# A change to a kernel

A Trainium2 kernel in raw Bass. Each change is traced through the code before it is run; then its result is given, and at the end why.

## The inputs

From the reference program:

~~~python
D_MODEL = 1024
BATCH = 1
SEQ = 512
DEPTH = 1
EPS = 1e-6
MLA_HEADS = 8
MLA_Q_LORA = 256
MLA_KV_LORA = 256
MLA_NOPE = 64
MLA_ROPE = 32
MLA_V = 64
MLA_QK = MLA_NOPE + MLA_ROPE
MLA_W = MLA_HEADS * MLA_V
ROPE_THETA = 10000.0
Q_BLOCK = 128
DN_HEADS = 8
DN_DK = 64
DN_DV = 64
DN_KW = DN_HEADS * DN_DK
DN_VW = DN_HEADS * DN_DV
DN_CONV = 5
DN_CHUNK = 64
MEM_TOKENS = 256
MEM_HEADS = 4
MEM_HD = 128
MEM_W = MEM_HEADS * MEM_HD
N_BRANCH = 3
D_FF = -(-8 * D_MODEL // (3 * 256)) * 256
IN_SIZES = (MLA_Q_LORA, MLA_KV_LORA, MLA_ROPE,
            DN_KW, DN_KW, DN_VW, DN_VW,
            2 * DN_HEADS, 2 * DN_HEADS,
            MEM_W,
            N_BRANCH * D_MODEL)
IN_COLS = sum(IN_SIZES)
kernel_name = "hybrid_mla_gdn_mem_encoder"
_drawn_inputs = setup_inputs
def setup_inputs(seed: int = 0) -> dict:
    key = jax.random.key(seed)
    ks = iter(jax.random.split(key, 40))
    f32 = jnp.float32
    nrm = lambda shape, fan_in: jax.random.normal(next(ks), shape, f32) * (fan_in ** -0.5)
    gain = lambda shape: 1.0 + 0.02 * jax.random.normal(next(ks), shape, f32)
    L = DEPTH
    x = jax.random.normal(next(ks), (BATCH, SEQ, D_MODEL), f32)
    mem = jax.random.normal(next(ks), (BATCH, MEM_TOKENS, D_MODEL), f32)
    positions = (jnp.arange(SEQ, dtype=jnp.int32)[None, :]
                 + jax.random.randint(next(ks), (BATCH, 1), 0, 4096, dtype=jnp.int32))
    a_log = jnp.log(jax.random.uniform(next(ks), (L, 2, DN_HEADS), f32, 1.0, 16.0))
    dt = jnp.exp(jax.random.uniform(next(ks), (L, 2, DN_HEADS), f32,
                                    float(np.log(1e-3)), float(np.log(1e-1))))
    dt_bias = dt + jnp.log(-jnp.expm1(-dt))
    return {
        "x": x,
        "mem": mem,
        "positions": positions,
        "norm_mix": gain((L, D_MODEL)),
        "w_in": nrm((L, D_MODEL, IN_COLS), D_MODEL),
        "mla_q_norm": gain((L, MLA_Q_LORA)),
        "mla_w_uq": nrm((L, MLA_Q_LORA, MLA_HEADS * MLA_QK), MLA_Q_LORA),
        "mla_kv_norm": gain((L, MLA_KV_LORA)),
        "mla_w_ukv": nrm((L, MLA_KV_LORA, MLA_HEADS * (MLA_NOPE + MLA_V)), MLA_KV_LORA),
        "dn_conv": nrm((L, DN_CONV, 2 * DN_KW + DN_VW), DN_CONV),
        "dn_a_log": a_log,
        "dn_dt_bias": dt_bias,
        "dn_out_norm": gain((L, DN_DV)),
        "mem_norm": gain((L, D_MODEL)),
        "mem_w_kv": nrm((L, D_MODEL, 2 * MEM_W), D_MODEL),
        "w_branch_mla": nrm((L, MLA_W, D_MODEL), MLA_W),
        "w_branch_dn": nrm((L, DN_VW, D_MODEL), DN_VW),
        "w_branch_mem": nrm((L, MEM_W, D_MODEL), MEM_W),
        "w_out": nrm((L, D_MODEL, D_MODEL), D_MODEL),
        "norm_ffn": gain((L, D_MODEL)),
        "ffn_w_gate_up": nrm((L, D_MODEL, 2 * D_FF), D_MODEL),
        "ffn_w_down": nrm((L, D_FF, D_MODEL), D_FF),
        "final_norm": gain((D_MODEL,)),
    }
def setup_inputs(seed=0):
    import zlib
    import numpy as np
    out = dict(_drawn_inputs(seed))
    spreads = {}
    factors = {'norm_mix': 4.131,
     'mla_q_norm': 21.451,
     'mla_kv_norm': 23.465,
     'dn_out_norm': 24.93,
     'mem_norm': 29.369,
     'norm_ffn': 13.97,
     'final_norm': 22.575}
    for name, (base, spread) in spreads.items():
        noise = np.random.default_rng([zlib.crc32(name.encode()), seed]).standard_normal(out[name].shape)
        drawn = base * np.exp(spread * noise) if base else spread * noise
        out[name] = __import__('jax').numpy.asarray(drawn.astype(out[name].dtype))
    for name, factor in factors.items():
        out[name] = (out[name] * factor).astype(out[name].dtype)
    return out
~~~

## The kernel

This version passes the check below. Parts that the changes do not touch are left out, as marked.

~~~python
from contextlib import ExitStack
import concourse.bass as bass
from concourse import mybir
import numpy as np
F32 = mybir.dt.float32
F32R = mybir.dt.float32r
BF16 = mybir.dt.bfloat16
I32 = mybir.dt.int32
ALU = mybir.AluOpType
ACT = mybir.ActivationFunctionType
AX = mybir.AxisListType
P = 128
SEQ, D = 512, 1024
NT, KD = SEQ // P, D // P
MEM = 256
NM = MEM // P
EPS = 1e-6
H, NOPE, ROPE, DV = 8, 64, 32, 64
# ... lines 19 to 24 left out
D_FF = 2816
NF = D_FF // P
LEVELS = 7
CHUNKS = SEQ // 64
BLOCK = 16
# ... lines 30 to 36 left out
PI_B = float(np.float32(round((TWO_PI - PI_A) * 2 ** 19) / 2 ** 19))
PI_C = float(np.float32(TWO_PI - PI_A - PI_B))
# ... lines 39 to 44 stand in the diff
    i = np.arange(P)
    row, col = i[:, None], i[None, :]
# ... lines 47 to 61 left out
def weight_blocks(w_in, w_uq, w_ukv, w_mem, w_br, w_out, w_gu, w_dn):
    def rows(w, c0, n, k0=0, k=KD):
        return w[k0 * P:(k0 + k) * P, c0:c0 + n].rearrange("(k p) n -> p k n", p=P)
# ... lines 65 to 77 stand in the diff
        out.append((("z", i), [rows(w_in, C_Z + 256 * i, 256)], KD, 256))
    for c in range(4):
        for b in range(3):
            out.append((("gate", c, b), [rows(w_in, C_GATE + b * D + 256 * c, 256)], KD, 256))
# ... lines 82 to 93 left out
def psum_uses():
    uses, count, ring = {}, [0] * 8, {}
    def use(key, bank):
        uses[key] = (bank, count[bank])
        count[bank] += 1
    def turn(key, banks):
        n = ring.get(banks, 0)
        ring[banks] = n + 1
        use(key, banks[n % len(banks)])
    low, high, every = (0, 1, 2, 3), (4, 5, 6, 7), tuple(range(8))
# ... lines 104 to 106 left out
    use(("vec2",), 5)
    for ct in range(CT):
        turn(("dn", ct), low)
    for cb in range(2):
        for t in range(NT):
# ... lines 112 to 119 stand in the diff
        turn(("mq", h), low)
    turn(("gc",), high)
# ... lines 122 to 130 stand in the diff
        for n in range(NT * heads):
            turn((name, "PT", n), (4, 5))
# ... lines 133 to 185 left out
        last = g - 1
# ... lines 187 to 242 left out
def hybrid_encoder_kernel(nc, tables, x, mem, positions, norm_mix, w_in, mla_q_norm, mla_w_uq, mla_kv_norm,
# ... lines 244 to 246 left out
    blocks = weight_blocks(w_in[0], mla_w_uq[0], mla_w_ukv[0], mem_w_kv[0],
                           [w_branch_mla[0], w_branch_dn[0], w_branch_mem[0]], w_out[0],
# ... lines 249 to 255 stand in the diff
    ctx = ExitStack()
    with ctx:
# ... lines 258 to 262 left out
        def put(name, shape, dt=F32):
            size = int(np.prod(shape[1:])) * (2 if dt == BF16 else 4)
            t = at(name, shape, dt, top[0])
            top[0] += (size + 31) // 32 * 32
            return t
        KB = 1024
        ident = put("ident", [P, P])
# ... lines 270 to 280 left out
        rowsel = put("rowsel", [P, 10])
        block_fb = put("block_fb", [P, 2, 272])
        vcol = put("vcol", [P, NV])
        pos_i = put("pos_i", [P, NT], I32)
        pos_f = put("pos_f", [P, NT])
# ... lines 286 to 292 stand in the diff
        small = put("small", [P, 4, 64])
        rstd = put("rstd", [P, 64])
        alog = put("alog", [P, 16])
        dtb = put("dtb", [P, 16])
        onorm = put("onorm", [P, 1])
# ... lines 298 to 308 left out
        hT_hi = at("hT_hi", [P, KD, SEQ], F32R, hbase)
        hT_lo = at("hT_lo", [P, KD, SEQ], F32R, hbase + 16 * KB)
        v0 = hbase + 32 * KB
        assert v0 + 106 * KB <= nc.sbuf_usable_end, (v0 + 106 * KB, nc.sbuf_usable_end)
        def v(name, shape, kb, dt=F32):
            return at(name, shape, dt, v0 + int(kb * KB))
# ... lines 315 to 317 left out
        oT_mem = v("oT_mem", [P, 4, SEQ], 40)
        x_tok = v("x_tok", [P, NT, D], 56)
        square = v("square", [P, D], 48)
        table_in = v("table_in", [P, MASKS, P], 80)
        vrow = v("vrow", [NV, P], 90)
# ... lines 323 to 329 stand in the diff
        memT_lo = v("memT_lo", [P, KD, MEM], 88, F32R)
# ... lines 331 to 337 stand in the diff
        o_row = v("o_row", [P, 512], 104)
        qT = v("qT", [QK, H, SEQ], 72)
        kT = v("kT", [QK, H, SEQ], 88)
        qk_tok = v("qk_tok", [P, 2, H * QK], 24)
# ... lines 342 to 388 left out
        def sem(name):
            return ctx.enter_context(nc.semaphore(name))
# ... lines 391 to 393 left out
        w_hi_done, w_lo_done, w_part_used = sem("w_hi_done"), sem("w_lo_done"), sem("w_part_used")
        act_done, dve_done, pool_done = sem("act_done"), sem("dve_done"), sem("pool_done")
# ... lines 396 to 417 left out
        split_hi = sem("split_hi")
# ... lines 419 to 424 stand in the diff
        k_copied = sem("k_copied")
        k_placed = sem("k_placed")
        kT_ready = sem("kT_ready")
        kr_roped = sem("kr_roped")
        dg_x = sem("dg_x")
# ... lines 430 to 476 left out
        def bank(key, parts=P, cols=512):
            return psum[0:parts, uses[key][0], 0:cols]
        def claim(pe, key):
            b, n = uses[key]
            if n > 0:
                pe.wait_ge(bank_free[b], n)
        def filled(eng, key):
            b, n = uses[key]
            eng.wait_ge(bank_full[b], n + 1)
        def released(eng, key):
            b, n = uses[key]
            eng.wait_ge(bank_free[b], n + 1)
        def full(key):
            return bank_full[uses[key][0]]
        def free(key):
# ... lines 492 to 499 stand in the diff
                    "down": lambda: ("down", i[0], NT - 1) if i[1] + 4 >= NF else None}[kind]()
            if last:
                filled(eng, last)
            else:
                eng.wait_ge(w_part_used, parts_before[n] + 1)
# ... lines 505 to 507 left out
        def hi(name):
            return wview(w_hi, index[name])
        def lo(name):
            return wview(w_lo, index[name])
# ... lines 512 to 515 left out
        def f32(ap):
            return ap.bitcast(F32)
# ... lines 518 to 526 left out
        def _(sp):
            xt = x[0].rearrange("(t p) d -> t p d", p=P)
            for t in range(NT):
                sp.dma_start(x_tok[:, t, :], xt[t]).then_inc(x_landed[t], 16)
            def move_blocks():
                for g in range(NT):
                    sp.wait_ge(lt_ready, 2 * g + 2)
                    square_of = LT[g][:, :, :, :].rearrange("p u j n -> p (u j) n")
                    for k in range(P // BLOCK):
                        b = slice(BLOCK * k, BLOCK * k + BLOCK)
                        sp.dma_start(block_n[g, :, k].rearrange("h r c -> r h c"), square_of[b, :, b]).then_inc(blocks_out[g], 16)
# ... lines 538 to 543 left out
            def blocks_back(q):
                for g in (2 * q, 2 * q + 1):
                    sp.wait_ge(blocks_out[g], 16 * (P // BLOCK))
                if q > 0:
                    sp.wait_ge(inverse_out[q - 1], 16)
                sp.dma_start(block_in[:, :], block_n[2 * q:2 * q + 2].rearrange("g h k r c -> (g h k) (r c)")).then_inc(blocks_in[q], 16)
            def blocks_inverse(q):
                sp.wait_ge(inverse_ready, q + 1)
                sp.dma_start(block_x[2 * q:2 * q + 2].rearrange("g h k r c -> (g h k) (r c)"), block_in[:, :]).then_inc(inverse_out[q], 16)
                sp.wait_ge(inverse_out[q], 16)
                filled(sp, ("G", NT - 1, 1, 1))
                for g in (2 * q, 2 * q + 1):
                    sp.dma_start(Zcomp[:, g, :, :], block_x[g].rearrange("h k r c -> (k r) h c")).then_inc(inverse_in[g], 16)
            for n, (name, sources, k, width) in enumerate(blocks):
                if n == FIRST_AFTER_DN:
                    move_blocks()
                    filled(sp, ("P1", NT - 2, LEVELS - 1, 1))
                    sp.wait_ge(z0_ready, 2 * NT)
                    sp.wait_ge(zm_first, 2 * NT)
                if n == FIRST_AFTER_DN + 1:
                    filled(sp, ("P1", NT - 1, LEVELS - 1, 1))
                    sp.wait_ge(tri_ready, 8 * NT)
                if n == FIRST_AFTER_DN + 2:
# ... lines 567 to 572 stand in the diff
                dst = w_raw[n % RAW][:, 0:k * width].rearrange("p (k n) -> p k n", k=k)
                if n == 0:
                    sp.dma_start(dst[:, 0:k // 2, :], sources[0][:, 0:k // 2, :]).then_inc(first_landed, 16)
                    sp.dma_start(dst[:, k // 2:k, :], sources[0][:, k // 2:k, :]).then_inc(w_landed[0], 32)
                    continue
                for s in sources:
                    c = s.shape[2]
                    sp.dma_start(dst[:, :, at_col:at_col + c], s).then_inc(w_landed[n % RAW], 32 // len(sources))
                    at_col += c
            ot = out[0].rearrange("(t p) d -> t p d", p=P)
            for t in (0, 2, 1, 3):
                sp.wait_ge(y_ready[t], 1)
                sp.dma_start(ot[t], y_out[:, t, :]).then_inc(out_stored, 16)
            sp.wait_ge(out_stored, 16 * NT)
        @block.gpsimd
        def _(pool):
# ... lines 589 to 595 left out
            pool.tensor_tensor(w_lo[0][:, half], w_raw[0][:, half], f32(w_hi[0][:, half]), ALU.subtract).then_inc(w_lo_done, 1)
# ... lines 597 to 599 left out
            pool.dma_start(freq[:, :], tables[:, NC:NC + ROPE // 2]).then_inc(consts_landed, 16)
            pool.dma_start(rowsel[:, :], tables[:, NC + ROPE // 2:NC + ROPE // 2 + 10]).then_inc(consts_landed, 16)
            pool.dma_start(pos_i[:, :], positions[0].rearrange("(t p) -> p t", p=P)).then_inc(consts_landed, 16)
            pool.dma_start(alog[:, :], dn_a_log[0].rearrange("a b -> (a b)").partition_broadcast(P)).then_inc(consts_landed, 16)
            pool.dma_start(dtb[:, :], dn_dt_bias[0].rearrange("a b -> (a b)").partition_broadcast(P)).then_inc(consts_landed, 16)
# ... lines 605 to 608 left out
            link_n = [0]
            def link(ins):
# ... lines 611 to 630 stand in the diff
                released(pool, ("uqB", t))
                qh = qk_tok[:, t % 2, :].rearrange("p (h n) -> p h n", n=QK)[:, :, NOPE:QK]
                cb, sb = (c[:, t, :].unsqueeze(1).broadcast_to([P, H, ROPE // 2]) for c in (cos, sin))
                rotate(qh, H, cb, sb, rope_x, q_roped, t + 1)
            pool.wait_ge(rstd_dn, 1)
            pool.wait_ge(k_copied_tok, NT)
            for t in range(NT):
                kv_ = k_tok[:, t, :].rearrange("p (h n) -> p h n", n=DK)
                pool.tensor_tensor(kv_, kv_, heads(rstd[:, 32 + t * 8:32 + t * 8 + 8]), ALU.mult).then_inc(tok_ready, 1)
# ... lines 640 to 654 left out
            def join(g, p):
# ... lines 656 to 658 left out
                pool.tensor_tensor(lt, lt, dec_lo[:, p, :, :], ALU.add).then_inc(lt_ready, 1)
            blocks = block_fb[:, :, 0:BLOCK * BLOCK].rearrange("p d (i k) -> p d i k", i=BLOCK)
# ... lines 661 to 675 left out
            def join_blocks():
                link(pool.memset(block_fb[:, 0, :].rearrange("p (i s) -> p i s", s=BLOCK + 1)[:, 0:BLOCK, 0:1], 1.0))
                pool.tensor_tensor(whole, blocks[:, 0], blocks[:, 1].rearrange("p i k -> p k i"), ALU.add).then_inc(inverse_ready, 1)
# ... lines 679 to 770 left out
        def _(pe):
            def need(name):
                pe.wait_ge(w_lo_done, index[name] + 1)
            def product(o, s_hi, s_lo, m_hi, m_lo, first, last):
                pe.matmul(o, s_hi, m_hi, start=first, stop=False)
                pe.matmul(o, s_hi, m_lo, start=False, stop=False)
                return pe.matmul(o, s_lo, m_hi, start=False, stop=last)
            def by_feature(key, wname, c0, a_hi, a_lo, n=SEQ, k_n=KD, source=None, m=P):
                claim(pe, key)
                o, c1 = bank(key, m, n), c0 + m
                wh, wl = hi(wname), lo(wname)
                for k in range(k_n):
                    if source:
                        released(pe, (source, k))
                    if wname == ("dn", 0) and c0 == 0 and k == k_n // 2:
                        need(wname)
                    last = product(o, wh[:, k, c0:c1], wl[:, k, c0:c1], a_hi[:, k, 0:n], a_lo[:, k, 0:n],
                                   k == 0, k == k_n - 1)
                last.then_inc(full(key), 1)
            def by_token(key, wname, c0, c1, a_hi, a_lo, t, k_n=KD, k0=0):
                claim(pe, key)
                o = bank(key, P, c1 - c0)
                wh, wl = hi(wname), lo(wname)
                for k in range(k_n):
                    m = product(o, a_hi[:, k0 + k, t * P:(t + 1) * P], a_lo[:, k0 + k, t * P:(t + 1) * P],
                                wh[:, k, c0:c1], wl[:, k, c0:c1], k == 0, k == k_n - 1)
                m.then_inc(full(key), 1)
# ... lines 798 to 804 left out
            pe.transpose(bank(("vec",), P, V_MEM), vrow[0:V_MEM, :], ident[0:V_MEM, 0:V_MEM]).then_inc(full(("vec",)), 1)
            idle_products(14)
            for t in range(NT):
                pe.wait_ge(xs_ready, t + 1)
                for k in range(KD):
# ... lines 810 to 814 left out
                    if t == NT - 1:
                        m.then_inc(full(("hT", k)), 1)
            for i in range(6):
# ... lines 818 to 821 left out
                for j in range(2):
                    by_feature(("dn", 2 * i + j), ("dn", i), j * P, hT_hi, hT_lo,
                                   source="hT" if (i, j) == (0, 0) else None)
                    if (i, j) == (0, 0):
# ... lines 826 to 859 stand in the diff
                if i == 0:
                    released(pe, ("memT", KD - 1))
                for j in range(2):
                    by_feature(("mk", 2 * i + j), ("mkv", i), j * P, memT_hi, memT_lo, n=MEM)
# ... lines 864 to 871 left out
            m.then_inc(full(key), 1)
            key = ("gtot",)
            claim(pe, key)
# ... lines 875 to 885 stand in the diff
                def scores(n):
                    t, h = divmod(n, nh)
                    key = (name, "S", n)
                    claim(pe, key)
                    pe.matmul(bank(key, P, cols), q_of(h)[:, t * P:(t + 1) * P], k_of(h), start=True,
                              stop=True).then_inc(full(key), 1)
                def turn(n):
                    key = (name, "PT", n)
                    released(pe, (name, "S", n))
                    claim(pe, key)
                    for k in range(nk):
                        m = pe.transpose(bank(key)[:, k * P:(k + 1) * P], p_tok[:, n % 2, k * P:(k + 1) * P], ident[:, :])
                    m.then_inc(full(key), 1)
# ... lines 899 to 904 stand in the diff
                    for k in range(nk):
                        m = pe.matmul(bank(key)[:, h * width:(h + 1) * width], pT[:, n % 2, k * P:(k + 1) * P],
                                      v_of(k, h), start=(k == 0), stop=(k == nk - 1))
                    m.then_inc(full(key) if h == nh - 1 else pv_done, 1)
                def rows(t):
                    key = (name, "oT", t)
                    claim(pe, key)
                    released(pe, (name, "O", t))
                    for k in range(4):
                        m = pe.transpose(bank(key)[:, k * P:(k + 1) * P], o_row[:, k * P:(k + 1) * P], ident[:, :])
                    m.then_inc(full(key), 1)
# ... lines 916 to 942 left out
            def head_T(which, t, ready):
                pe.wait_ge(ready, t + 1)
                for g in range(2):
# ... lines 946 to 951 left out
                    m.then_inc(full(key), 1)
            def to_tokens(t, pt):
# ... lines 954 to 957 left out
                m.then_inc(full(key), 1)
            def turn_keys(k):
# ... lines 960 to 964 left out
                m.then_inc(full(key), 1)
# ... lines 966 to 989 left out
            def turn_rows():
# ... lines 991 to 995 left out
                m.then_inc(full(key), 1)
            def scaled_keys(g):
                for d in range(2):
# ... lines 999 to 1003 left out
                    m.then_inc(full(key), 1)
# ... lines 1005 to 1268 left out
            for half in range(2):
                for kk in range(2):
# ... lines 1271 to 1273 left out
                    wh, wl = hi(("wo", half, kk)), lo(("wo", half, kk))
# ... lines 1275 to 1286 left out
            def turn_x1(k, t):
# ... lines 1288 to 1290 left out
                if t == NT - 1:
                    m.then_inc(full(("h2T", k)), 1)
            for t in range(NT):
                pe.wait_ge(xs_ready, 2 * NT + NM + t + 1)
# ... lines 1295 to 1303 left out
            for half in range(2):
                for f0 in range(0, NF, 4):
# ... lines 1306 to 1309 left out
                    wh, wl = hi(name), lo(name)
                    for t in range(NT):
# ... lines 1312 to 1317 left out
                        if f0 + 4 >= NF:
                            m.then_inc(full(key), 1)
                    if f0 + 4 < NF:
                        m.then_inc(w_part_used, 1)
        @block.scalar
        def _(act):
            link_n = [0]
            def link(ins):
                link_n[0] += 1
                ins.then_inc(act_done, 1)
                act.wait_ge(act_done, link_n[0])
            def A(o, i, f=ACT.Copy, **kw):
                return nc.scalar.activation(o, i, f, **kw)
            def prep(name):
                if name is None:
                    return
                n = index[name]
                act.wait_ge(w_landed[n % RAW], 32 * (n // RAW + 1))
                if n >= 2:
                    consumed(act, n - 2)
                size = blocks[n][2] * blocks[n][3]
                A(w_hi[n % 2][:, 0:size], w_raw[n % RAW][:, 0:size]).then_inc(w_hi_done, 1)
# ... lines 1340 to 1343 left out
            def squares(src, scratch, dst, scale=1.0):
# ... lines 1345 to 1347 left out
                A(scratch, src, ACT.Square, scale=scale, accum_out=dst).then_inc(ssq_ready, 1)
# ... lines 1349 to 1355 left out
            def split_T(key, dst, vec, cols=SEQ):
                filled(act, key)
                A(dst, bank(key, P, cols), scale=vcol[:, vec:vec + 1]).then_inc(split_hi, 1)
            act.dma_start(ident[:, :], tables[:, 0:P]).then_inc(vec_landed, 16)
# ... lines 1360 to 1372 left out
            def first_weights(k0, landed, target, done):
                act.wait_ge(landed, target)
                c = slice(k0 * 256, (k0 + KD // 2) * 256)
                A(w_hi[0][:, c], w_raw[0][:, c]).then_inc(done, 1)
            first_weights(0, first_landed, 16, first_hi)
            act.wait_ge(x_rstd, 2)
            A(x_tok[:, NT - 1, D // 2:D], x_tok[:, NT - 1, D // 2:D], scale=rstd[:, NT - 1:NT]).then_inc(xs_right, 1)
# ... lines 1380 to 1383 left out
            prep(("dn", 1))
            filled(act, ("vec2",))
            A(vcol[:, V_MEM:NV], bank(("vec2",), P, NV)[:, V_MEM:NV]).then_inc(free(("vec2",)), 1)
            released(act, ("vec2",))
# ... lines 1388 to 1393 stand in the diff
                    c = V_CONV + 2 * CT + ct
                    A(dnT[:, ct, :], bank(("dn", ct)), scale=vcol[:, c:c + 1]).then_inc(conv_first, 1)
                    if ct > 0:
                        released(act, ("dn", ct - 1))
                        A(dnT[:, ct - 1, :], dnT[:, ct - 1, :], ACT.Silu).then_inc(dnT_ready, 1)
                if i in (2, 3):
                    act.wait_ge(mem_landed, 16)
                    squares(mem_tok[:, i - 2, :], square[:, :], small[:, 0, 30 + i:31 + i])
            root("mem", small[:, 2, 32:32 + NM], small[:, 1, 32:32 + NM])
            for cb in range(2):
                prep(after(("c", cb)))
# ... lines 1405 to 1415 stand in the diff
                    released(act, ("dn", CT - 1))
                    A(dnT[:, CT - 1, :], dnT[:, CT - 1, :], ACT.Silu).then_inc(dnT_ready, 1)
                for k in range(4 * cb, 4 * cb + 4):
                    split_T(("memT", k), memT_hi[:, k, :], V_MEM + k, MEM)
            act.wait_ge(rope_in, 1)
# ... lines 1421 to 1433 stand in the diff
            link(A(dg[:, 4, :], dg[:, 4, :], ACT.Ln, bias=1.0))
# ... lines 1435 to 1446 left out
            for i in range(2):
                prep(after(("mkv", i)))
                for j in range(2):
                    key = ("mk", 2 * i + j)
                    filled(act, key)
# ... lines 1452 to 1465 stand in the diff
                    t, h = divmod(n, nh)
# ... lines 1467 to 1483 left out
            act.wait_ge(gc_ready, 1)
            link(A(dg[:, 4, :], dg[:, 0, :], ACT.Exp))
            link(A(edec[:, :], dg[:, 5, :], ACT.Exp))
            A(egl[:, :], dg[:, 1, :], ACT.Exp).then_inc(gc_ready, 1)
            attention("mem", MH, NM, 0, oT_mem, memory_values)
            prep(("ukv", 0))
            out_T("mem", NT - 1, oT_mem)
            def heads_T(which, dst, t, ready):
# ... lines 1492 to 1496 left out
            for t in range(NT):
# ... lines 1498 to 1503 left out
                for pt in range(2):
# ... lines 1505 to 1511 left out
                    A(square2[:, n % 2, :], bank(key), ACT.Square).then_inc(free(key), 1)
# ... lines 1513 to 1725 left out
        def _(dve):
            link_n = [0]
            def link(ins):
                link_n[0] += 1
                ins.then_inc(dve_done, 1)
                dve.wait_ge(dve_done, link_n[0])
            def tt(o, a, b, op):
                return dve.tensor_tensor(o, a, b, op)
            def prep(name):
                if name is None:
                    return
                n = index[name]
                size = blocks[n][2] * blocks[n][3]
                dve.wait_ge(w_hi_done, n + 1)
                tt(w_lo[n % 2][:, 0:size], w_raw[n % RAW][:, 0:size], f32(w_hi[n % 2][:, 0:size]),
                   ALU.subtract).then_inc(w_lo_done, 1)
# ... lines 1742 to 1744 left out
            def mean_squares(cols, width, squared=0):
                if squared:
                    dve.wait_ge(ssq_ready, squared)
                dve.tensor_scalar(small[:, 1, cols], small[:, 0, cols], 1.0 / width, EPS, ALU.mult, ALU.add).then_inc(ms_ready, 1)
# ... lines 1749 to 1752 left out
            def root_of(which, cols, dst, t=0, done=None):
# ... lines 1754 to 1760 left out
                if done:
                    ins.then_inc(done, 1)
# ... lines 1763 to 1770 left out
            def scaled_x(t, n=D):
                dve.tensor_scalar(x_tok[:, t, 0:n], x_tok[:, t, 0:n], rstd[:, t:t + 1], None, ALU.mult).then_inc(xs_ready, 1)
# ... lines 1773 to 1785 left out
            tt(w_lo[0][:, half], w_raw[0][:, half], f32(w_hi[0][:, half]), ALU.subtract).then_inc(first_lo, 1)
# ... lines 1787 to 1790 left out
            for i in range(6):
# ... lines 1792 to 1796 left out
                if i == 5:
                    dve.wait_ge(ssq_ready, NT + NM)
                    dve.tensor_scalar(small[:, 1, 32:32 + NM], small[:, 0, 32:32 + NM], 1.0 / D, EPS, ALU.mult,
                                      ALU.add).then_inc(ms_ready, 1)
# ... lines 1801 to 1835 left out
            for cb in range(2):
                prep(after(("c", cb)))
                for k in range(4 * cb, 4 * cb + 4):
                    split_T(KD + k, ("memT", k), memT_hi[:, k, :], memT_lo[:, k, :], V_MEM + k, MEM)
                if cb == 0:
# ... lines 1841 to 1860 stand in the diff
            link(dve.tensor_scalar(dg[:, 4, :], dg[:, 4, :], -1.0, None, ALU.mult))
            link(dve.tensor_scalar(dg[:, 3, :], dg[:, 3, :], 1.0, None, ALU.add))
            tt(view(2), view(4), each(alog[:, :]), ALU.mult).then_inc(dg_g, 1)
# ... lines 1864 to 1869 left out
            def attention(name, nh, nk, pv_before, beside=lambda n: None):
                cols = nk * P
# ... lines 1872 to 1876 left out
                    dve.tensor_reduce(smax[:, n % 4:n % 4 + 1], bank((name, "S", n), P, cols), AX.X, ALU.max,
                                      negate=True).then_inc(max_ready, 1)
# ... lines 1879 to 1918 left out
            link(dve.tensor_scalar(dg[:, 2, :], dg[:, 0, :], -1.0, None, ALU.mult))
# ... lines 1920 to 1925 stand in the diff
            for t in range(NT):
                for pt in range(2):
                    n = 2 * t + pt
                    released(dve, ("tok", t, pt))
                    dve.tensor_reduce(small[:, 0, pt * 32 + t * 8:pt * 32 + t * 8 + 8],
                                      square2[:, n % 2, :].rearrange("p (h n) -> p h n", n=DK), AX.X,
                                      ALU.add).then_inc(sq_ready, 1)
# ... lines 1933 to 1948 left out
            dve.tensor_scalar(rstd[:, 0:32], rstd[:, 0:32], DK ** -0.5, None, ALU.mult).then_inc(rstd_dn, 1)
            dve.wait_ge(kr_roped, 1)
            for t in range(NT):
# ... lines 1952 to 1956 left out
                for i, nm in enumerate(("kvA", "kvB")):
                    key = (nm, t)
# ... lines 1959 to 1965 stand in the diff
                    filled(dve, key)
                    if u == 0:
# ... lines 1968 to 1971 left out
            def rows_split():
# ... lines 1973 to 1976 left out
                dve.tensor_scalar(lhs_rows[:, :, :], two, rowsel[:, 0:1], rowsel[:, 1:2], ALU.mult, ALU.add).then_inc(rows_ready, 1)
# ... lines 1978 to 1984 left out
            def gap(kind, g, p):
# ... lines 1986 to 1988 left out
                dve.scalar_tensor_tensor(out=dec[:, p, :, :], in0=quad(key), scalar=0.0, in1=dec[:, p, :, :], op0=ALU.min,
                                         op1=ALU.subtract).then_inc(free(key), 1)
# ... lines 1991 to 2021 left out
            def latent_turned(n):
                key = ("mla", "PT", n)
                filled(dve, key)
                if n >= 4:
# ... lines 2026 to 2028 left out
                    else:
                        dve.wait_ge(pv_pairs, t * (H // 2 - 1) + pair + 1)
# ... lines 2031 to 2316 left out
~~~

## The check

Each version is built for the chip and then run in the instruction-level simulator with its race detector on. The run must end, and the outputs must be finite and agree with the reference within bounds. A version can fail by a data race, a semaphore race, a deadlock, NaN or inf, wrong values, a read of memory that it has not written, or a refusal by the build. The simulator fills memory that was never written with NaN and refuses most reads of bytes that still belong to an earlier tile.

## Change 1, to the kernel above

~~~diff
--- before.py
+++ after.py
@@ -39,6 +39,8 @@
 FAR = 4096.0
 MAGIC = 1.5 * 2 ** 23
 C_Q, C_KV, C_KR, C_DN, C_Z, C_AB, C_MQ, C_GATE = 0, 256, 512, 544, 2080, 2592, 2624, 3136
+CW = 288
+MV_PARTS = ((0, 2), (2, 3), (5, 3))
 V_MIX, V_MEM, V_FFN, V_Q, V_KV, V_CONV = 0, 8, 16, 24, 26, 28
 NV = V_CONV + TAPS * CT
 def shape_tables():
@@ -65,13 +67,14 @@
     out = []
     for i in range(6):
         out.append((("dn", i), [rows(w_in, C_DN + 256 * i, 256)], KD, 256))
-    out.append((("c", 0), [rows(w_in, C_Q, 256)], KD, 256))
-    out.append((("c", 1), [rows(w_in, C_KV, 256)], KD, 256))
-    out.append((("c", 2), [rows(w_in, C_KR, 32), rows(w_in, C_AB, 32)], KD, 64))
+    out.append((("c", 0), [rows(w_in, C_AB, 32, 0, KD - 1), rows(w_in, C_Q, 256, 0, KD - 1)], KD - 1, CW))
+    out.append((("c", 1), [rows(w_in, C_KV, CW, 0, KD - 1)], KD - 1, CW))
     for i in range(2):
         out.append((("mq", i), [rows(w_in, C_MQ + 256 * i, 256)], KD, 256))
-    for i in range(4):
+    for i in range(2):
         out.append((("mkv", i), [rows(w_mem, 256 * i, 256)], KD, 256))
+    for i, (k0, k) in enumerate(MV_PARTS):
+        out.append((("mkv", 2 + i), [rows(w_mem, 512, 512, k0, k)], k, 512))
     out.append((("uq", 0), [rows(w_uq, 0, H * QK, k=2)], 2, H * QK))
     out.append((("ukv", 0), [rows(w_ukv, 0, H * 128, k=2)], 2, H * 128))
     for i in range(2):
@@ -112,8 +115,6 @@
             turn(("c", cb, t), low)
         for k in range(4):
             turn(("memT", 4 * cb + k), high)
-    turn(("kab",), low)
-    turn(("kabT",), high)
     for k in range(4):
         turn(("cT", k), high)
     for h in range(MH):
@@ -122,9 +123,8 @@
     turn(("gtot",), high)
     for h in range(MH):
         turn(("mk", h), low)
-    for i in range(2):
-        for m in range(NM):
-            use(("mv", i, m), (4, 3, 6, 7)[2 * i + m])
+    for m in range(NM):
+        use(("mv", m), 6 + m)
     def attention(name, heads, score_banks):
         for n in range(NT * heads):
             turn((name, "S", n), score_banks)
@@ -249,7 +249,7 @@
                            ffn_w_gate_up[0], ffn_w_down[0])
     index = {b[0]: n for n, b in enumerate(blocks)}
     uses = psum_uses()
-    in_sum = [b[0][0] == "wo" and b[0][2] == 0 or b[0][0] == "down" and b[0][2] + 4 < NF for b in blocks]
+    in_sum = [b[0] in (("mkv", 2), ("mkv", 3)) or b[0][0] == "wo" and b[0][2] == 0 or b[0][0] == "down" and b[0][2] + 4 < NF for b in blocks]
     parts_before = [sum(in_sum[:n]) for n in range(len(blocks))]
     FIRST_AFTER_DN = index[("z", 0)]
     RAW = 3
@@ -286,7 +286,7 @@
         cos = put("cos", [P, NT, ROPE // 2])
         sin = put("sin", [P, NT, ROPE // 2])
         lhs_rows = at("lhs_rows", [P, 2, P], F32R, top[0])
-        krab = put("krab", [P, NT, 64])
+        krot = put("krot", [P, NT, 32])
         warm = put("warm", [P, 8])
         block_in = at("block_in", [P, 256], F32, top[0])
         rope_k = put("rope_k", [P, 4, NT * ROPE // 2])
@@ -323,7 +323,10 @@
         rope_t = v("rope_t", [P, 3, NT * ROPE // 2], 52)
         cT_hi = v("cT_hi", [P, 4, SEQ], 48, F32R)
         cT_lo = v("cT_lo", [P, 4, SEQ], 56, F32R)
-        c_tok = v("c_tok", [P, NT, 512], 64)
+        c_tok = v("c_tok", [P, NT, 2 * CW], 32)
+        c7_raw = v("c7_raw", [P, 2 * CW], 24)
+        c7_hi = v("c7_hi", [P, 2 * CW], 26.25, F32R)
+        c7_lo = v("c7_lo", [P, 2 * CW], 28.5, F32R)
         v_mla = v("v_mla", [P, NT, 512], 64)
         mqT = v("mqT", [P, MH, SEQ], 72)
         memT_hi = v("memT_hi", [P, KD, MEM], 80, F32R)
@@ -331,7 +334,6 @@
         mem_tok = v("mem_tok", [P, NM, D], 96)
         mkT = v("mkT", [P, MH, MEM], 96)
         mv_tok = v("mv_tok", [P, NM, 512], 100)
-        kab = v("kab", [64, SEQ], 24)
         p_tok = v("p_tok", [P, 2, 512], 24)
         pT = v("pT", [P, 2, 512], 28)
         pT4 = [v("pT4a", [P, 2, 512], 28), v("pT4b", [P, 2, 512], 20)]
@@ -419,6 +421,9 @@
         conv_first = sem("conv_first")
         dnT_ready = sem("dnT_ready")
         c_copied = sem("c_copied")
+        c7_landed = sem("c7_landed")
+        c7_rounded = sem("c7_rounded")
+        c7_split = sem("c7_split")
         max_ready = sem("max_ready")
         q_roped = sem("q_roped")
         qT_ready = sem("qT_ready")
@@ -492,8 +497,8 @@
             return bank_free[uses[key][0]]
         def consumed(eng, n):
             kind, *i = blocks[n][0]
-            last = {"dn": lambda: ("dn", 2 * i[0] + 1), "c": lambda: ("c", i[0], NT - 1) if i[0] < 2 else ("kab",), "mq": lambda: ("mq", 2 * i[0] + 1),
-                    "mkv": lambda: ("mk", 2 * i[0] + 1) if i[0] < 2 else ("mv", i[0] - 2, NM - 1),
+            last = {"dn": lambda: ("dn", 2 * i[0] + 1), "c": lambda: ("c", i[0], NT - 1), "mq": lambda: ("mq", 2 * i[0] + 1),
+                    "mkv": lambda: ("mk", 2 * i[0] + 1) if i[0] < 2 else ("mv", NM - 1) if i[0] == 1 + len(MV_PARTS) else None,
                     "uq": lambda: ("uqB", NT - 1), "ukv": lambda: ("kvB", NT - 1), "z": lambda: ("z", 2 * i[0] + 1),
                     "gate": lambda: ("gate", i[0], i[1], 1), "br": lambda: ("br", i[0], i[1], 1),
                     "wo": lambda: ("wo", i[0], NT - 1) if i[1] == 1 else None, "gu": lambda: ("u", i[0]),
@@ -567,6 +572,10 @@
                     filled(sp, ("Zc", NT - 1, 1))
                 if n == RAW:
                     sp.wait_ge(first_lo, 1)
+                if n == 5:
+                    last_rows = w_in[0][(KD - 1) * P:KD * P, :]
+                    sp.dma_start(c7_raw[:, 0:32], last_rows[:, C_AB:C_AB + 32]).then_inc(c7_landed, 16)
+                    sp.dma_start(c7_raw[:, 32:2 * CW], last_rows[:, C_Q:C_Q + 544]).then_inc(c7_landed, 16)
                 if n >= RAW:
                     sp.wait_ge(w_lo_done, n - RAW + 1)
                 at_col = 0
@@ -611,20 +620,23 @@
                 link_n[0] += 1
                 ins.then_inc(pool_done, 1)
                 pool.wait_ge(pool_done, link_n[0])
-            def rotate(xh, n, cb, sb, scratch, done, count):
+            def rotate(xh, n, cb, sb, scratch, done, count, to=None):
                 w = ROPE // 2
                 t = [scratch[:, i, 0:n * w].rearrange("p (h w) -> p h w", w=w) for i in range(4)]
                 lo_, hi_ = xh[:, :, 0:w], xh[:, :, w:2 * w]
+                to = xh if to is None else to
                 for dst, half, table in ((t[0], lo_, cb), (t[1], hi_, sb), (t[2], lo_, sb)):
                     link_n[0] += 1
                     pool.tensor_tensor(dst, half, table, ALU.mult).then_inc(pool_done, 1)
                 link(pool.tensor_tensor(t[3], hi_, cb, ALU.mult))
-                link(pool.tensor_tensor(lo_, t[0], t[1], ALU.subtract))
-                pool.tensor_tensor(hi_, t[2], t[3], ALU.add).then_inc(done, 1)
+                link(pool.tensor_tensor(to[:, :, 0:w], t[0], t[1], ALU.subtract))
+                pool.tensor_tensor(to[:, :, w:2 * w], t[2], t[3], ALU.add).then_inc(done, 1)
                 pool.wait_ge(done, count)
+            pool.wait_ge(c7_rounded, 1)
+            pool.tensor_tensor(c7_lo[:, :], c7_raw[:, :], f32(c7_hi[:, :]), ALU.subtract).then_inc(c7_split, 1)
             pool.wait_ge(rope_ready, 2)
-            released(pool, ("kabT",))
-            rotate(krab[:, :, 0:ROPE], NT, cos[:, :, :], sin[:, :, :], rope_k, kr_roped, 1)
+            pool.wait_ge(c_copied, 2 * NT)
+            rotate(c_tok[:, :, 2 * CW - ROPE:2 * CW], NT, cos[:, :, :], sin[:, :, :], rope_k, kr_roped, 1, krot[:, :, :])
             released(pool, ("mem", "oT", NT - 1))
             for t in range(NT):
                 released(pool, ("uqA", t))
@@ -826,34 +838,35 @@
                         pe.wait_ge(vec2_landed, 16 * 5)
                         claim(pe, ("vec2",))
                         pe.transpose(bank(("vec2",), P, NV), vrow[:, :], ident[0:NV, 0:NV]).then_inc(full(("vec2",)), 1)
+            def latent(cb, t):
+                key, tok, cols = ("c", cb, t), slice(t * P, (t + 1) * P), slice(CW * cb, CW * cb + CW)
+                claim(pe, key)
+                o = bank(key, P, CW)
+                wh, wl = hi(("c", cb)), lo(("c", cb))
+                for k in range(KD - 1):
+                    product(o, hT_hi[:, k, tok], hT_lo[:, k, tok], wh[:, k, :], wl[:, k, :], k == 0, False)
+                pe.wait_ge(c7_split, 1)
+                product(o, hT_hi[:, KD - 1, tok], hT_lo[:, KD - 1, tok], c7_hi[:, cols], c7_lo[:, cols], False,
+                        True).then_inc(full(key), 1)
             for cb in range(2):
                 need(("c", cb))
                 for t in range(NT):
-                    by_token(("c", cb, t), ("c", cb), 0, 256, hT_hi, hT_lo, t)
+                    latent(cb, t)
                 pe.wait_ge(xs_ready, NT + NM)
                 for k in range(4 * cb, 4 * cb + 4):
                     claim(pe, ("memT", k))
                     for t in range(NM):
                         m = pe.transpose(bank(("memT", k))[:, t * P:(t + 1) * P], mem_tok[:, t, k * P:(k + 1) * P], ident[:, :])
                     m.then_inc(full(("memT", k)), 1)
-            need(("c", 2))
-            by_feature(("kab",), ("c", 2), 0, hT_hi, hT_lo, m=64)
             for i in range(2):
                 need(("mq", i))
                 for j in range(2):
                     by_feature(("mq", 2 * i + j), ("mq", i), j * P, hT_hi, hT_lo)
-                    if (i, j) == (0, 0):
-                        key = ("kabT",)
-                        claim(pe, key)
-                        released(pe, ("kab",))
-                        for t in range(NT):
-                            m = pe.transpose(bank(key)[:, t * 64:(t + 1) * 64], kab[:, t * P:(t + 1) * P], ident[0:64, 0:64])
-                        m.then_inc(full(key), 1)
             pe.wait_ge(xs_ready, 2 * NT + NM)
             for k in range(4):
                 claim(pe, ("cT", k))
                 for t in range(NT):
-                    m = pe.transpose(bank(("cT", k))[:, t * P:(t + 1) * P], c_tok[:, t, k * P:(k + 1) * P], ident[:, :])
+                    m = pe.transpose(bank(("cT", k))[:, t * P:(t + 1) * P], c_tok[:, t, 32 + k * P:32 + (k + 1) * P], ident[:, :])
                 m.then_inc(full(("cT", k)), 1)
             for i in range(2):
                 need(("mkv", i))
@@ -875,11 +888,21 @@
             pe.matmul(bank(key, P, 64), ones[:, :], dg[:, 2, :], start=True, stop=True).then_inc(full(key), 1)
             def memory_values(n):
                 if n == -1:
-                    for i in (2, 3):
-                        need(("mkv", i))
-                        for j in range(2):
-                            by_token(("mv", i - 2, j), ("mkv", i), 0, 256, memT_hi, memT_lo, j)
-                    released(pe, ("mv", 1, NM - 1))
+                    for i, (k0, kn) in enumerate(MV_PARTS):
+                        name = ("mkv", 2 + i)
+                        need(name)
+                        wh, wl = hi(name), lo(name)
+                        for j in range(NM):
+                            key, tok = ("mv", j), slice(j * P, (j + 1) * P)
+                            if i == 0:
+                                claim(pe, key)
+                            for k in range(kn):
+                                m = product(bank(key), memT_hi[:, k0 + k, tok], memT_lo[:, k0 + k, tok], wh[:, k, :], wl[:, k, :],
+                                            k0 + k == 0, k0 + k == KD - 1)
+                            if k0 + kn == KD:
+                                m.then_inc(full(key), 1)
+                        if k0 + kn < KD:
+                            m.then_inc(w_part_used, 1)
             def attention(name, nh, nk, q_of, k_of, v_of, width, beside=lambda n: None):
                 total = NT * nh
                 cols = nk * P
@@ -899,6 +922,9 @@
                 def values(n):
                     t, h = divmod(n, nh)
                     key = (name, "O", t)
+                    if n == 0:
+                        for j in range(NM):
+                            released(pe, ("mv", j))
                     if h == 0:
                         claim(pe, key)
                     released(pe, (name, "PT", n))
@@ -1388,6 +1414,9 @@
             for i in range(6):
                 if i > 0:
                     prep(after(("dn", i)))
+                if i == 4:
+                    act.wait_ge(c7_landed, 32)
+                    A(c7_hi[:, :], c7_raw[:, :]).then_inc(c7_rounded, 1)
                 for j in range(2):
                     ct = 2 * i + j
                     filled(act, ("dn", ct))
@@ -1405,11 +1434,11 @@
                 for t in range(NT):
                     key = ("c", cb, t)
                     filled(act, key)
-                    A(c_tok[:, t, 256 * cb:256 * cb + 256], bank(key, P, 256)).then_inc(c_copied, 1)
+                    A(c_tok[:, t, CW * cb:CW * cb + CW], bank(key, P, CW)).then_inc(c_copied, 1)
                     n = cb * NT + t
                     if n >= 4:
                         released(act, ("c", (n - 4) // NT, (n - 4) % NT))
-                    ins = A(square[:, 256 * (n % 4):256 * (n % 4) + 256], bank(key, P, 256), ACT.Square,
+                    ins = A(square[:, 256 * (n % 4):256 * (n % 4) + 256], bank(key, P, CW)[:, 32 - 32 * cb:CW - 32 * cb], ACT.Square,
                             accum_out=small[:, 0, cb * NT + t:cb * NT + t + 1])
                     ins.then_inc(free(key), 1)
                 if cb == 0:
@@ -1421,13 +1450,8 @@
             w = NT * ROPE // 2
             A(sin[:, :, :].rearrange("p t w -> p (t w)"), rope_t[:, 0, :], ACT.Sin).then_inc(rope_ready, 1)
             A(cos[:, :, :].rearrange("p t w -> p (t w)"), rope_t[:, 1, :], ACT.Sin).then_inc(rope_ready, 1)
-            prep(("mq", 0))
             root("c", small[:, 2, 0:2 * NT], small[:, 1, 0:2 * NT])
-            filled(act, ("kab",))
-            A(kab[:, :], bank(("kab",), 64)).then_inc(free(("kab",)), 1)
             prep(("mq", 1))
-            filled(act, ("kabT",))
-            A(krab[:, :, :].rearrange("p t n -> p (t n)"), bank(("kabT",), P, 256)).then_inc(free(("kabT",)), 1)
             act.wait_ge(dg_x, 1)
             link(A(dg[:, 4, :], dg[:, 0, :], ACT.Abs))
             link(A(dg[:, 4, :], dg[:, 4, :], ACT.Exp, scale=-1.0))
@@ -1452,14 +1476,13 @@
                     A(mkT[:, 2 * i + j, :], bank(key, P, 256), scale=MHD ** -0.5).then_inc(free(key), 1)
             prep(("mkv", 3))
             def memory_values(n):
-                if n == 0:
-                    for i in range(2):
-                        for j in range(2):
-                            key = ("mv", i, j)
-                            filled(act, key)
-                            A(mv_tok[:, j, 256 * i:256 * i + 256], bank(key, P, 256)).then_inc(free(key), 1)
-                        if i == 0:
-                            prep(("uq", 0))
+                if n == 1:
+                    prep(("mkv", 4))
+                    prep(("uq", 0))
+                    for j in range(NM):
+                        key = ("mv", j)
+                        filled(act, key)
+                        A(mv_tok[:, j, :], bank(key)).then_inc(free(key), 1)
             def attention(name, nh, nk, base_n, dst, beside=lambda n: None):
                 cols = nk * P
                 for n in range(NT * nh):
@@ -1841,20 +1864,18 @@
                     rope_angles()
             released(dve, ("c", 1, NT - 1))
             dve.tensor_scalar(small[:, 1, 0:2 * NT], small[:, 0, 0:2 * NT], 1.0 / LORA, EPS, ALU.mult, ALU.add).then_inc(ms_ready, 1)
-            prep(("mq", 0))
             root_of("c", slice(0, 2 * NT), rstd[:, 0:2 * NT])
             dve.wait_ge(c_copied, 2 * NT)
             for t in range(NT):
-                dve.tensor_scalar(c_tok[:, t, 0:256], c_tok[:, t, 0:256], rstd[:, t:t + 1], None, ALU.mult)
-                dve.tensor_scalar(c_tok[:, t, 256:512], c_tok[:, t, 256:512], rstd[:, NT + t:NT + t + 1], None,
+                dve.tensor_scalar(c_tok[:, t, 32:CW], c_tok[:, t, 32:CW], rstd[:, t:t + 1], None, ALU.mult)
+                dve.tensor_scalar(c_tok[:, t, CW:2 * CW - 32], c_tok[:, t, CW:2 * CW - 32], rstd[:, NT + t:NT + t + 1], None,
                                   ALU.mult).then_inc(xs_ready, 1)
             prep(("mq", 1))
-            released(dve, ("kabT",))
-            ab = krab[:, :, :].rearrange("p t (u n) -> p t u n", u=4)
+            ab = c_tok[:, :, 0:32].rearrange("p t (u n) -> p t u n", u=2)
             view = lambda i: dg[:, i, :].rearrange("p (t n) -> p t n", t=NT)
             each = lambda s: s.unsqueeze(1).broadcast_to([P, NT, 16])
-            link(tt(view(0), ab[:, :, 2, :], each(dtb[:, :]), ALU.add))
-            dve.tensor_copy(view(1), ab[:, :, 3, :]).then_inc(dg_x, 1)
+            link(tt(view(0), ab[:, :, 0, :], each(dtb[:, :]), ALU.add))
+            dve.tensor_copy(view(1), ab[:, :, 1, :]).then_inc(dg_x, 1)
             dve.wait_ge(dg_e, 1)
             link(dve.scalar_tensor_tensor(out=dg[:, 4, :], in0=dg[:, 0, :], scalar=0.0, in1=dg[:, 4, :],
                                           op0=ALU.max, op1=ALU.add))
@@ -1920,6 +1941,7 @@
             tt(dg[:, 5, :], dg[:, 1, :], dg[:, 0, :], ALU.subtract).then_inc(gc_ready, 1)
             def query_weights(n):
                 if n == -1:
+                    prep(("mkv", 4))
                     prep(("uq", 0))
             attention("mem", MH, NM, 0, query_weights)
             prep(("ukv", 0))
@@ -1959,7 +1981,7 @@
                     dve.wait_ge(k_copied, 2 * t + i + 1)
                     dve.tensor_copy(dst[:, 4 * i:4 * i + 4, 0:NOPE],
                                     bank(key).rearrange("p (h n) -> p h n", n=128)[:, :, 0:NOPE]).then_inc(free(key), 1)
-                kr = krab[:, t:t + 1, 0:ROPE].broadcast_to([P, H, ROPE])
+                kr = krot[:, t:t + 1, :].broadcast_to([P, H, ROPE])
                 dve.tensor_copy(dst[:, :, NOPE:QK], kr).then_inc(k_placed, 1)
                 for u in (2 * t - 4, 2 * t - 3) if t >= 2 else ():
                     key = ("tok", u, 2)
~~~

### Trace

1. Inventory, in diff order.
- CW = 288 and MV_PARTS are added.
- Weight blocks: c shrinks from three blocks to two of 7x288; mkv gains three 512-wide K-parts.
- PSUM keys: kab and kabT go; ("mv", m) sits on banks 6 and 7.
- in_sum and parts_before count mkv 2 and 3.
- krab [P,4,64] becomes krot [P,4,32].
- c_tok moves to v offset 32 with 576 columns; c7_raw, c7_hi, c7_lo sit at 24, 26.25 and 28.5; kab goes.
- Three c7 semaphores are added, and consumed() gets new keys.
- SP: two c7 DMAs at n == 5.
- Pool: c7_lo, and a rotation out of c_tok into krot.
- PE: latent(), shifted cT columns, K-split memory values, a wait in values(0).
- ACT: c7_hi, wider copies, mv copies at n == 1.
- DVE: shifted columns, ab taken from c_tok, prep of mkv 4, kr from krot.

2. Block numbering. Before: dn 0..5, c 6..8, mq 9,10, mkv 11..14, uq 15. Now: dn 0..5, c 6,7, mq 8,9, mkv 10..14, uq 15. Is mq 0 still prepared once its explicit prep is removed? `prep(after(("dn", i)))` follows an explicit prep of dn 1, which points to after() naming the next block. Then after(c 1), formerly c 2, is now mq 0, on both ACT and DVE. Block sizes are 2016, 1024 and 1536 elements, under the 2048 of an ordinary block.

3. Landing counts. c 0 has two sources, each adding 32 // 2 = 16; their columns 32 + 256 = 288 fill the width. c 1 has one source adding 32. The c7 DMAs total 32, and ACT waits for the full 32. Pool waits c7_rounded, which ACT increments after that wait, and PE waits c7_split. Each new c7 operand therefore has its producer ordered before its reader.

4. Columns. c_tok holds ab at 0:32, q at 32:288, kv at 288:544, kr at 544:576. The c7 DMA brings ab, then 544 columns from C_Q: the same order. The cT transposes start at 32 + 128k and end at 544. The squares read 32:288 for cb 0 and 0:256 for cb 1. ab with u=2 yields the former u=2 and u=3 of krab. All the indices agree.

5. Weight release. Preparing mkv 4 (n=14) consumes block 12: last is None, so w_part_used >= 0+1. uq (15) consumes 13: >= 2. PE increments once after each of the first two parts. ukv (16) consumes 14, giving ("mv", 1). The later wo and down waits shift by 2 through the same parts_before.

6. Memory values in PSUM. Each bank gets one group, start at k=0 and stop at k=7, across three parts: banks 6 and 7 remain separate, and 512 fp32 fill a bank exactly. ACT copies bank by bank and values(0) waits for both releases before reading mv_tok, so the data order holds.

7. Could this wait in a circle? DVE's `prep(("mkv", 4))` at -1 waits for ACT's w_hi_done, given only at ACT's n == 1; PE stays inside memory_values(-1) until then. Whether scores and maxima 0 and 1 precede the -1 call is in left-out lines. It remains open and carries little of the verdict.

8. krot. lhs_rows is 1024 bytes at the top[0] that krab (1024 bytes) used to occupy. krot takes 512 and warm 32, so lhs_rows now also covers warm and the first 480 bytes of rope_k and block_in. rope_k is finished before DVE's `dve.wait_ge(kr_roped, 1)`. block_in is DMA-written by SP in blocks_back, while lhs_rows feeds the delta-net stage. SP waits blocks_out, itself behind lt_ready; whether every PE read of lhs_rows precedes that, and when warm is written, is in lines left out. This is a real new overlap, undecided here.

9. c_tok bytes. Size 4 * 576 * 4 = 9216 bytes, so it covers v offsets 32 to 41 KiB. `oT_mem = v("oT_mem", [P, 4, SEQ], 40)` covers 40 to 48 KiB. The last KiB is shared. Which rows lie there? t=3 begins at 6912; its kr columns 544:576 lie at 9088..9216, that is 40.875..41 KiB, which is oT_mem[:, 0, 224:256]. Columns from about 320 up of t=3 lie there as well.

10. Are the readers of that tail done before oT_mem is written?
- PE's cT transposes read up to 9088. ACT's oT copies follow later PE work that they wait for, so these are ordered.
- DVE's scaling is ordered to PE by xs_ready.
- Pool's rotation reads c_tok[:, :, 544:576] in four multiplies. It starts after rope_ready 2 and c_copied 8, and its completions go to pool_done (waited on by Pool alone) and kr_roped.
- The printed waiter on kr_roped is DVE's `dve.wait_ge(kr_roped, 1)`, after DVE's `attention("mem", ...)` and the rstd_dn work.
- Pool itself next waits `released(pool, ("mem", "oT", NT - 1))`, a wait of Pool on ACT and not the reverse.

11. The writer is ACT: `attention("mem", MH, NM, 0, oT_mem, memory_values)` and then `out_T("mem", NT - 1, oT_mem)`. Its printed chain runs through PE and DVE softmax work, and none of those waits includes kr_roped. Could c7_split order it? No: Pool increments it before the rotation starts. Before the change Pool read krab, outside this region, so no such edge was needed. The architecture overview in the Trainium skill says engines run in parallel and synchronize only through semaphores. The rotation being early in time supplies no edge.

12. Remaining places. c7 at 24..30.75 KiB overlaps p_tok and pT; Pool's c7 reads reach PE through c7_split before the attention writes there. What else occupied 24..41 KiB during the convolution is in left-out declarations. DVE's scaling and Pool's kr read touch disjoint columns.

13. Weighing. The strongest finding is the unordered pair: Pool's rotation reading the c_tok tail, and ACT writing oT_mem over the same bytes. It needs no unlucky timing for a race detector to report. The lhs_rows overlap with block_in or warm would be another race, met later; the n == 1 wait is a smaller deadlock chance. The forecast is a data race, short of certain because ACT's left-out lines could hold a wait.

Verdict before the run: it fails with a data race (chance of passing: 22 in 100).

### Result

The version failed with a data race.

~~~text
RaceCondition: Single-core race (core 0)
WRITE(oT_mem_94) without proper synchronization with prior op READ(c_tok_102) which is Pool instruction #27, but this WRITE is only synchronized with Pool instructions through #24.
Prior Instruction I-459 :  PL TensorTensor out=[dt.float32@rope_k_70_set+128:[[256, 128], [1, 64]]] in=[dt.float32@c_tok_102_set+544:[[2304, 128], [576, 4], [1, 16]], dt.float32@sin_65_set:[[64, 128], [1, 64]]] op=AluOpType.mult  update:S[pool_done]++1
Current Instruction I-7131 : ACT Activation wait:S[bank_full3]>=10 out=[dt.float32@oT_mem_94_set+128:[[2048, 128], [512, 4], [1, 128]]] in=[dt.float32@psum_set+1536:[[4096, 128], [1, 512]], 0, 1, 0] func=ActivationFunctionType.Copy  update:S[bank_free3]++1
~~~

## Trying a fix

Steps 9 to 11 found it: Pool #27, I-459, reads c_tok+544; ACT I-7131 writes oT_mem+128, synchronized only through #24. ACT needs kr_roped before mem attention. Step 8's likely second overlap, block_in under lhs_rows, comes from the same shrinking and moving; reserving krab's 512 lost bytes removes it.

~~~diff
--- before.py
+++ after.py
@@ -288,4 +288,5 @@
         lhs_rows = at("lhs_rows", [P, 2, P], F32R, top[0])
         krot = put("krot", [P, NT, 32])
+        top[0] += 512
         warm = put("warm", [P, 8])
         block_in = at("block_in", [P, 256], F32, top[0])
@@ -1509,4 +1510,5 @@
             link(A(edec[:, :], dg[:, 5, :], ACT.Exp))
             A(egl[:, :], dg[:, 1, :], ACT.Exp).then_inc(gc_ready, 1)
+            act.wait_ge(kr_roped, 1)
             attention("mem", MH, NM, 0, oT_mem, memory_values)
             prep(("ukv", 0))
~~~

kr_roped follows all four multiplies, so every oT_mem write by ACT comes after them. The rotation needs only rope_ready and c_copied, both raised earlier by ACT, so no circle is expected. The padding restores the former total of 1024 bytes and the distance from lhs_rows to warm and block_in. The remaining risk is a later fault from the c_tok or weight-block changes in left-out lines. Chance of passing: 82 in 100.

The patched version passed the check.

The run confirms that the version with both hunks passes; it was not run on a chip. `act.wait_ge(kr_roped, 1)` cures the race but stands earlier than the race needs: it can hold ACT before its first attention work until the rotation has ended. Of ACT's `oT_mem` copies, only the t = 1 copy shares bytes with the rotation's reads, so for this race the wait could stand just before that copy; this was not run. `top[0] += 512` rests on a guess at left-out lines, untested alone, and gives up 512 bytes a partition. "needs only rope_ready and c_copied" is false: `pool.wait_ge(c7_rounded, 1)` comes first, also raised earlier by ACT.

## Why change 1 failed

The rule comes from the architecture overview of the Trainium skill: engines run in parallel and synchronize only through semaphores. Before change 1 Pool read `krab`, and `c_tok` lay at 64 to 72 KiB, clear of `oT_mem`. A chip therefore has no order here either, and a late Pool would read attention output as rotary keys. That was not run.

The trace in hindsight. Step 10 is inexact in one point: `pool.wait_ge(done, count)` in `rotate` is a second printed waiter on `kr_roped` and Pool's next wait after the rotation, but Pool's wait on itself orders nothing for ACT. Steps 9 and 11 and the rest of step 10 decided it and hold.

Steps 7, 8 and 12 rested on left-out lines, and step 2 inferred `after`. The patched version keeps the `prep(("mkv", 4))` order and ends its run, so step 7's circle does not occur in the simulator.

Step 8's overlap is absent from the patched version: the 512 bytes of `krot` and the 512 added after it make 1024, the size of `lhs_rows`, so `warm`, `block_in` and `rope_k` lie past it. Whether it would have raced is not run.

To carry over. When a buffer is moved and widened, recompute its last byte against each neighbour, and for every reader or writer on another engine find the chain of semaphore waits that orders it against the neighbour's accesses, above all when a reader formerly read a different buffer.
